# A change to a kernel

A Trainium2 kernel in Tile. Each change is traced through the code before it is run; then its result is given, and at the end why.

## The inputs

From the reference program:

~~~python
D_MODEL = 1024
BATCH = 1
SEQ = 512
DEPTH = 2
DEC_BATCH = 8
DEC_SEQ = 8
PAST_LEN = 1024
PAGE_SIZE = 128
N_EVEN = (DEPTH + 1) // 2
N_ODD = DEPTH // 2
A_WIDTH = D_MODEL // 2
CHUNK = 128
A_GROUPS = 4
A_GROUP_DIM = A_WIDTH // A_GROUPS
B_HEADS = 4
B_QK_DIM = 64
B_V_DIM = 2 * B_QK_DIM
B_WIDTH = B_HEADS * B_V_DIM
IN_EVEN_WIDTH = 2 * A_WIDTH + 2 * B_HEADS * 2 * B_QK_DIM + B_WIDTH
Q_BLOCK = 128
SCALE = B_QK_DIM ** -0.5
SSM_GROUP = 16
SSM_GROUPS = D_MODEL // SSM_GROUP
SSM_STATE = 64
D_FF = ((8 * D_MODEL // 3 + 255) // 256) * 256
EPS = 1e-6
kernel_name = 'hybrid_sgu_diffattn_s5_step'
_first_inputs = setup_inputs
_narrow_inputs = setup_inputs
~~~

The reference program's inputs, by name, type and shape:

~~~text
x_prompt: float32 [1, 512, 1024]
x_sample: float32 [8, 8, 1024]
cache_k: float32 [1, 80, 128, 4, 128]
cache_v: float32 [1, 80, 128, 4, 128]
page_table: int32 [8, 8]
state_ssm_re: float32 [1, 8, 64, 64]
state_ssm_im: float32 [1, 8, 64, 64]
norm_mix: float32 [2, 1024]
norm_ffn: float32 [2, 1024]
norm_final: float32 [1024]
w_in_even: float32 [1, 1024, 2560]
w_out_even: float32 [1, 1024, 1024]
sgu_norm: float32 [1, 512]
sgu_w: float32 [1, 4, 128, 128]
sgu_b: float32 [1, 4, 128]
lambda_q1: float32 [1, 64]
lambda_k1: float32 [1, 64]
lambda_q2: float32 [1, 64]
lambda_k2: float32 [1, 64]
attn_subln: float32 [1, 128]
ssm_a_re: float32 [1, 64, 64]
ssm_a_im: float32 [1, 64, 64]
ssm_log_dt: float32 [1, 64]
ssm_b_re: float32 [1, 64, 64, 16]
ssm_b_im: float32 [1, 64, 64, 16]
ssm_c_re: float32 [1, 64, 16, 64]
ssm_c_im: float32 [1, 64, 16, 64]
ssm_d: float32 [1, 1024]
w_glu: float32 [1, 1024, 2048]
b_glu: float32 [1, 2048]
w_ffn_in: float32 [2, 1024, 5632]
w_ffn_out: float32 [2, 2816, 1024]
~~~

## The kernel

This version passes the check below. Parts that the changes do not touch are left out, as marked.

~~~python
import math
from contextlib import ExitStack
import concourse.bass as bass
import concourse.tile as tile
from concourse import mybir
from concourse._compat import with_exitstack
from concourse.masks import make_identity
F32 = mybir.dt.float32
F32R = mybir.dt.float32r
I32 = mybir.dt.int32
AF = mybir.ActivationFunctionType
ALU = mybir.AluOpType
AX = mybir.AxisListType
P = 128
NT = 576
NP = 512
HF = 288
DM = 1024
KD = 8
FF = 2816
NF = 22
# ... lines 22 to 29 stand in the diff
        self.sides = []
    def add(self, gen, pace):
        s = [gen, pace, 0.0]
        self.sides.append(s)
        return s
    def tick(self, amount=1.0):
        for s in list(self.sides):
            s[2] += s[1] * amount
            while s[2] >= 1.0 and s in self.sides:
                s[2] -= 1.0
                self.step(s)
    def step(self, s):
        try:
# ... lines 43 to 48 stand in the diff
            for s in todo:
                if s in self.sides:
                    self.step(s)
@with_exitstack
def kernel_body(ctx, tc, I, O, stop=None, dbg=None):
    nc = tc.nc
    V, A, G, PE, SP = nc.vector, nc.scalar, nc.gpsimd, nc.tensor, nc.sync
    cp = ctx.enter_context(tc.tile_pool(name="cp", bufs=1))
    wr = ctx.enter_context(tc.tile_pool(name="wr", bufs=NWR))
    wh = ctx.enter_context(tc.tile_pool(name="wh", bufs=2))
    ring = ctx.enter_context(tc.tile_pool(name="ring", bufs=NR))
    ap = ctx.enter_context(tc.tile_pool(name="ap", bufs=NA))
    pg = ctx.enter_context(tc.tile_pool(name="pg", bufs=NPG))
# ... lines 62 to 67 left out
    def nm(s):
        cnt[0] += 1
        return f"{s}_{cnt[0]}"
    def blk(name, shape=(P, NT), dt=F32):
        return ring.tile(list(shape), dt, tag="ring", name=nm(name))
    def ablk(name, shape=(P, NT), dt=F32):
        return ap.tile(list(shape), dt, tag="ap", name=nm(name))
    def small(name, n, dt=F32):
        return sm.tile([P, n], dt, tag=f"sm{n}", name=nm(name))
    def bank(name, shape=(P, 512)):
        return ps.tile(list(shape), F32, tag="bank", name=nm(name))
    def mbank(name):
        return pm.tile([P, 512], F32, tag="mm", name=nm(name))
    def const(name, shape, dt=F32):
        return cp.tile(list(shape), dt, tag=name, name=name)
    def half(t, hf):
        return t[:, HF * hf:HF * hf + HF]
    def h2(t):
        return t.rearrange("p (h c) -> p h c", h=2)
    def f32(t):
        return t.bitcast(F32)
    drv = Driver()
    ident = const("ident", [P, P])
    make_identity(nc, ident)
# ... lines 92 to 98 stand in the diff
        r0 += n
    NV = r0
    vps = bank("vps")
# ... lines 102 to 109 stand in the diff
            n = P if i < 4 else 64
            src = I["x_prompt"][0, P * i:P * i + P] if i < 4 else I["x_sample"].rearrange("b t d -> (b t) d")
            xt[i][hf] = blk("xt", (P, 512))
            SP.dma_start(out=xt[i][hf][0:n], in_=src[:, 512 * hf:512 * hf + 512])
    def rsqrt(v, n, parts=P):
        ii = small("rsi", n, I32)[0:parts]
        V.tensor_scalar(ii, v.bitcast(I32), 1, None, op0=ALU.logical_shift_right)
# ... lines 117 to 130 left out
    def bcast_rows(rstd):
        pb = [bank("rbp"), bank("rbq")]
        rb = rp.tile([P, NT], F32, tag="rb", name=nm("rb"))
# ... lines 134 to 144 left out
    def split(src, scale=None):
        hi = blk("hi", dt=F32R)
        lo = blk("lo", dt=F32R)
        if scale is None:
            A.copy(hi, src)
            V.tensor_tensor(lo, src, f32(hi), op=ALU.subtract)
        else:
            A.activation(hi, src, AF.Copy, scale=scale)
            V.scalar_tensor_tensor(lo, src, scale, f32(hi), op0=ALU.mult, op1=ALU.subtract)
        return hi, lo
    units = []
    def unit(pairs, nk, body, key=None):
        units.append(dict(w=pairs, nk=nk, body=body))
# ... lines 158 to 167 left out
    def wsplit(raw, nk, o, lo_eng=None):
        hi = wh.tile([P, 8, P], F32R, tag="wh", name=nm("wh"))
        lo = wh.tile([P, 8, P], F32R, tag="wl", name=nm("wl"))
        src = raw[:, 0:nk, o:o + P]
# ... lines 172 to 174 left out
    def unit_mm(hl, xs, nk, evac, kmajor):
        hi, lo = hl
# ... lines 177 to 200 left out
    class Stream:
        def __init__(self):
# ... lines 203 to 205 left out
            self.done = 0
        def push(self, parts, nk, xs, evac, kmajor=False):
            ld = dict(load=parts, lnk=nk)
            for j in range(2):
                self.q.append(dict(ld=ld, j=j, nk=nk, xs=xs, evac=evac[j], km=kmajor and j == 0))
        def prefetch(self):
            while self.nl < len(self.q) and self.nl < self.done + 2 * NWR:
# ... lines 213 to 216 left out
            while self.nsp < len(self.q) and self.nsp < self.done + 2:
                u = self.q[self.nsp]
                u["hl"] = wsplit(u["ld"]["raw"], u["nk"], P * u["j"], G if self.nsp < 2 else None)
                self.nsp += 1
        def run(self, upto):
            while self.done < upto:
                self.prefetch()
                u = self.q[self.done]
                for _ in unit_mm(u["hl"], u["xs"], u["nk"], u["evac"], u["km"]):
                    drv.tick()
                self.done += 1
    W = Stream()
    w_in = I["w_in_even"][0]
    gx = [None] * KD
    qT = [None] * 4
    kT = [None] * 4
# ... lines 233 to 243 stand in the diff
               kmajor=(dst is qT and j == 0))
    for dst, c0 in ((qT, 1024), (kT, 1536), (vbT, 2048), (vT, 512), (uT, 0)):
        for j in range(2):
            push_in(dst, c0, j)
    W.prefetch()
    dX = [dp.tile([P, NT], F32, name=f"dX{k}") for k in range(KD)]
    ssq0 = small("ssq0", 10)
    V.memset(ssq0, 0.0)
    for hf in range(2):
        for i in range(5):
            n = P if i < 4 else 64
            junk = blk("junk", (P, 512))
            A.activation(junk[0:n], xt[i][hf][0:n], AF.Square, accum_out=ssq0[0:n, 2 * i + hf:2 * i + hf + 1])
    for k in range(KD):
        hf, c = k // 4, (k % 4) * P
        pa, pb = (bank("xT"), bank("xU")) if k % 2 == 0 else (mbank("xT"), bank("xU"))
        for i in range(4):
            PE.transpose(pa[:, P * i:P * i + P], xt[i][hf][:, c:c + P], ident)
        PE.transpose(pb[:, 0:64], xt[4][hf][0:64, c:c + P], ident[0:64, 0:64])
        hi = blk("gxh", dt=F32R)
        lo = blk("gxl", dt=F32R)
        x0 = blk("x")
        gk = g_mix0[:, k:k + 1]
        for pt, cs in ((pa, slice(0, NP)), (pb[:, 0:64], slice(NP, NT))):
            A.activation(hi[:, cs], pt, AF.Copy, scale=gk)
            V.scalar_tensor_tensor(lo[:, cs], pt, gk, f32(hi[:, cs]), op0=ALU.mult, op1=ALU.subtract)
            V.tensor_copy(x0[:, cs], pt)
        A.dma_start(out=dX[k], in_=x0)
        gx[k] = (hi, lo)
    class Stat0:
        rb = None
        def steps(self):
            yield
            s5 = small("s5", 5)
            V.tensor_reduce(s5, ssq0.rearrange("p (i h) -> p i h", h=2), axis=AX.X, op=ALU.add)
# ... lines 279 to 282 left out
        def start(self):
            self.gen = drv.add(self.steps(), 1.0)
        def need(self):
            if self.rb is None:
                drv.drain(self.gen)
# ... lines 288 to 290 left out
    def rows_out(srcT, h, po, smp):
        tp = bank("rows")
        for i in range(4):
            PE.transpose(tp[:, P * i:P * i + P], srcT[h][:, P * i:P * i + P], ident)
        tq = bank("rowt")
        PE.transpose(tq[0:64, 0:P], srcT[h][:, NP:NT], ident)
        t = blk("rows", (P, 4, P))
        A.copy(t, tp.rearrange("p (i d) -> p i d", i=4))
        V.tensor_copy(smp[:, h, :], tq[0:64, 0:P])
        SP.dma_start(out=po[0, 0].rearrange("(i p) h d -> h p i d", p=P)[h], in_=t)
        return t
# ... lines 302 to 307 stand in the diff
        V.tensor_copy(smp["kn"][:, h, :], kT[h][:, NP:NT])
# ... lines 309 to 323 stand in the diff
    A.dma_start(out=sub_b, in_=I["attn_subln"][0:1].partition_broadcast(P).rearrange("p o d -> p (o d)"))
    lamt = blk("lamt", (P, 256))
    for n, key in enumerate(("lambda_q1", "lambda_k1", "lambda_q2", "lambda_k2")):
        A.dma_start(out=lamt[:, 64 * n:64 * n + 64], in_=I[key][0:1].partition_broadcast(P).rearrange("p o d -> p (o d)"))
    sgw = blk("sgw", (P, 4, P))
    A.dma_start(out=sgw, in_=I["sgu_w"][0].rearrange("g t s -> t g s"))
    ptt = blk("ptt", (P, 64, 2), I32)
    A.dma_start(out=ptt, in_=I["page_table"].rearrange("a b -> (a b)").bitcast(I32)
                .rearrange("(n two) -> n two", two=2).partition_broadcast(P))
# ... lines 333 to 336 left out
    lams = const("lams", [P, 4])
    V.tensor_reduce(lams[:, 0:2], lamp.rearrange("p (a c) -> p a c", a=2), axis=AX.X, op=ALU.add)
    A.activation(lams[:, 0:2], lams[:, 0:2], AF.Exp)
    V.scalar_tensor_tensor(lams[:, 2:3], lams[:, 0:1], LAM0, lams[:, 1:2], op0=ALU.add, op1=ALU.subtract)
    V.tensor_scalar(lams[:, 3:4], lams[:, 2:3], -1.0, None, op0=ALU.mult)
    neglam = lams[:, 3:4]
    V.tensor_scalar(sub_b, sub_b, 1.0 - LAM0, None, op0=ALU.mult)
    cmask = const("cmask", [P, P])
    G.memset(cmask, 0.0)
    G.affine_select(out=cmask, in_=cmask, compare_op=ALU.is_ge, fill=-1e30, base=0, pattern=[[-1, P]], channel_multiplier=1)
    wps = bank("wps")
    for g in range(4):
        PE.transpose(wps[:, P * g:P * g + P], sgw[:, g, :], ident)
    WT = blk("WT", (P, 4, P))
    A.copy(WT, wps.rearrange("p (g t) -> p g t", g=4))
    G.affine_select(out=WT, in_=WT, compare_op=ALU.is_ge, fill=0.0, base=0, pattern=[[0, 4], [1, P]], channel_multiplier=-1)
# ... lines 353 to 367 left out
    G.iota(coli, pattern=[[1, P]], base=0, channel_multiplier=0)
# ... lines 369 to 379 left out
    G.iota(mtmp2[:, 0:112], pattern=[[0, 14], [1, 8]], base=0, channel_multiplier=0)
# ... lines 381 to 384 left out
    V.tensor_scalar(maskw.rearrange("p a b -> p (a b)"), maskw.rearrange("p a b -> p (a b)"), 1.0, 1e30,
                    op0=ALU.subtract, op1=ALU.mult)
    pidx = const("pidx", [P, 64], I32)
    V.scalar_tensor_tensor(pidx, ptt[:, :, 0], P, ri[:, 0:1].to_broadcast([P, 64]), op0=ALU.mult, op1=ALU.add)
    bmask = const("bmask", [64, 8, 8])
    bm1 = small("bm1", P, I32)
    G.iota(bm1[0:64, 0:64], pattern=[[1, 8], [0, 8]], base=0, channel_multiplier=0)
# ... lines 392 to 397 left out
    V.tensor_scalar(bmask.rearrange("p a b -> p (a b)"), bm4[0:64, 0:64], bm3[0:64, 0:1], None, op0=ALU.is_equal)
    w8 = blk("w8", (8, 4, 8, 8))
    V.tensor_copy(w8, WT[0:8, :, 0:8].unsqueeze(2).to_broadcast([8, 4, 8, 8]))
    r8 = const("r8", [8, 8, 8])
    V.tensor_copy(r8, ident[0:8, 0:8].unsqueeze(1).to_broadcast([8, 8, 8]))
    bps = bank("bps")
    PE.matmul(bps[0:64, 0:256], lhsT=r8.rearrange("p a b -> p (a b)"), rhs=w8.rearrange("p g a b -> p (g a b)"), start=True, stop=True)
# ... lines 405 to 412 stand in the diff
            es = []
            sums = small("sums", 2)
            for e in range(2):
                sp = bank("S")
                PE.matmul(sp[:, 0:n], lhsT=qT[h][64 * e:64 * e + 64, P * i:P * i + P],
                          rhs=kT[h][64 * e:64 * e + 64, 0:n], start=True, stop=True)
                V.tensor_tensor(sp[:, n - P:n], sp[:, n - P:n], cmask, op=ALU.add)
                m = small("m", 1)
                V.reduce_max(m, sp[:, 0:n], axis=AX.X)
# ... lines 422 to 424 left out
                A.activation(p[:, 0:n], sp[:, 0:n], AF.Exp, bias=nmx, scale=0.125, accum_out=sums[:, e:e + 1])
                es.append(p)
            return es, sums
        def weights(i, es, sums):
# ... lines 429 to 434 left out
            tp = bank("AT")
            for j in range(i + 1):
                PE.transpose(tp[:, P * j:P * j + P], es[0][:, P * j:P * j + P], ident)
            at = blk("at", (P, 512))
            A.copy(at[:, 0:n], tp[:, 0:n])
            return at
        def values(h, i, at, o):
            op = bank("O")
            for j in range(i + 1):
                PE.matmul(op[:, 0:P], lhsT=at[:, P * j:P * j + P], rhs=Vh[h][:, j, :],
                          start=(j == 0), stop=(j == i))
            V.tensor_copy(o[:, P * i:P * i + P], op[:, 0:P])
        def normed(h, o):
            sq = blk("osq", (P, 512))
            G.tensor_tensor(sq, o, o, op=ALU.mult)
            ss = small("oss", 4)
            V.tensor_reduce(ss, sq.rearrange("p (i d) -> p i d", i=4), axis=AX.X, op=ALU.add)
            r = rstd_from(ss, 4, P)
            o4 = o.rearrange("p (i d) -> p i d", i=4)
            V.tensor_tensor(o4, o4, sub_b.unsqueeze(1).to_broadcast([P, 4, P]), op=ALU.mult)
            V.tensor_tensor(o4, o4, r.unsqueeze(2).to_broadcast([P, 4, P]), op=ALU.mult)
        def out(h, o):
# ... lines 457 to 464 stand in the diff
            if t < len(todo):
                pr[t] = probs(*todo[t])
                yield
            if 0 <= t - 1 < len(todo):
                at[t - 1] = weights(todo[t - 1][1], *pr.pop(t - 1))
                yield
            if 0 <= t - 2 < len(todo):
# ... lines 472 to 477 stand in the diff
                yield
            if 0 <= t - 4 < len(todo) and todo[t - 4][1] == 3:
                h = todo[t - 4][0]
                out(h, o.pop(h))
                yield
    def sample_attn():
        Qz = [ablk("Qz", (P, 2, NB, 32)) for _ in range(2)]
        for t in Qz:
            G.memset(t, 0.0)
        for h in range(4):
            for e in range(2):
                for par in range(2):
                    dst = Qz[h // 2][64 * e:64 * e + 64, h % 2, :, 16 * par + 8 * e:16 * par + 8 * e + 8]
                    dst = dst.rearrange("p (bp two) q -> p bp two q", two=2)[:, :, par, :]
                    src = qT[h][64 * e:64 * e + 64, NP:NT].rearrange("p (bp two q) -> p bp two q", two=2, q=8)[:, :, par, :]
                    V.tensor_copy(dst, src)
        OS = [ablk("OS", (P, 4, P)) for _ in range(2)]
        atn = ablk("atn", (64, 4, 80))
# ... lines 496 to 535 stand in the diff
            for b2 in range(2):
                for h in range(4):
                    PE.matmul(sp[32 * h:32 * h + 32, 0:64], lhsT=Qz[h // 2][:, h % 2, 2 * bp + b2, :], rhs=kn[:, h, :],
                              start=(b2 == 0), stop=(b2 == 1), tile_position=(0, 32 * h))
            sn = small("sn", 64)
            V.tensor_tensor(sn, sp[:, 0:64], maskw[:, 6 - 2 * bp:14 - 2 * bp, :].rearrange("p a b -> p (a b)"), op=ALU.add)
            V.reduce_max(mx[:, 2:3], sn, axis=AX.X)
            nmx = small("nmx", 1)
            V.reduce_max(nmx, mx, axis=AX.X)
            V.tensor_scalar(nmx, nmx, -0.125, None, op0=ALU.mult)
            sums = small("ssum", 3)
            for c in range(2):
                A.activation(S[c], S[c], AF.Exp, bias=nmx, scale=0.125, accum_out=sums[:, c:c + 1])
            A.activation(sn, sn, AF.Exp, bias=nmx, scale=0.125, accum_out=sums[:, 2:3])
            yield
            st = small("st", 1)
            V.tensor_reduce(st, sums, axis=AX.X, op=ALU.add)
            rc = small("src", 1)
            V.reciprocal(rc, st)
            V.tensor_tensor(rc, rc, sgn, op=ALU.mult)
            C = small("C", 64)
            V.tensor_scalar(C, csel, rc, None, op0=ALU.mult)
            yield
            tp = bank("satp")
            for c in range(8):
# ... lines 561 to 658 stand in the diff
        def __init__(self):
            self.acc = rp.tile([P, 640], F32, tag="acc", name=nm("acc"))
            G.memset(self.acc[:, NT:640], 0.0)
            self.n = 0
            self.rb = None
            self.gen = None
        def add(self, x):
            if self.n == 0:
                A.activation(self.acc[:, 0:NT], x, AF.Square)
            else:
                q = blk("sq")
                A.activation(q, x, AF.Square)
                G.tensor_tensor(self.acc[:, 0:NT], self.acc[:, 0:NT], q, op=ALU.add)
            self.n += 1
        def tm(self):
            pb = bank("ssq")
            for i in range(5):
                PE.matmul(pb[:, i:i + 1], lhsT=self.acc[:, P * i:P * i + P], rhs=ones[:, 0:1], start=True, stop=True)
            return rstd_from(pb[:, 0:5], 5, DM)
# ... lines 678 to 683 left out
        def start(self):
            self.gen = drv.add(self.steps(), 1.0)
        def need(self):
            if self.rb is None:
                drv.drain(self.gen)
# ... lines 689 to 700 left out
    def ev_o(m):
        def f(hf, pt):
# ... lines 703 to 708 left out
            gx1[m] = split(x1[m], g_ffn0[:, m:m + 1])
            st1.add(x1[m])
        return f
    xs_a, xs_o = [None] * 4, [None] * 4
    for mp in range(4):
        W.push([(w_out, 0, 256 * mp, 256)], 4, xs_a, [ev_a(2 * mp), ev_a(2 * mp + 1)])
    for mp in range(4):
        W.push([(w_out, 4, 256 * mp, 256)], 4, xs_o, [ev_o(2 * mp), ev_o(2 * mp + 1)])
    def side(gen, pace):
# ... lines 718 to 739 stand in the diff
        tc.keep_in_program_order(SP.dma_start(out=xa[m], in_=dX[m]))
# ... lines 741 to 748 stand in the diff
            dbg(f"aoh{j}", ao[j][0])
            dbg(f"aol{j}", ao[j][1])
    if stop == "p2":
        return
    W.run(36)
    if stop == "p3":
# ... lines 755 to 757 left out
    def push_ffn(l, gx, stat, xin, ev_last):
        wi, wo = I["w_ffn_in"][l], I["w_ffn_out"][l]
        cur = list(xin)
        nxt = {}
        for pi, (f0, nf) in enumerate(FPARTS):
            hs = [None] * nf
            sg = {}
            def ev_gate(f, sg=sg):
                def fn(hf, pt):
                    if hf == 0:
                        sg[f] = blk("tg")
                    t = sg[f]
# ... lines 770 to 773 left out
            def ev_up(f, hs=hs, sg=sg):
                def fn(hf, pt):
# ... lines 776 to 779 left out
                    if hf == 1:
                        V.tensor_tensor(t, t, sg.pop(f), op=ALU.mult)
                        hs[f] = split(t)
# ... lines 783 to 796 left out
            for f in range(nf):
                W.push([(wi, 0, P * (f0 + f), P), (wi, 0, FF + P * (f0 + f), P)], KD, gx, [ev_gate(f), ev_up(f)], kmajor=(f0 + f == 0))
            for mp in range(4):
                W.push([(wo, f0, 256 * mp, 256)], nf, hs, [ev(2 * mp), ev(2 * mp + 1)])
    dG = [dp.tile([P, 8, P], F32, name=f"dG{k}") for k in range(KD)]
    dF = [dp.tile([P, 8, P], F32, name=f"dF{k}") for k in range(KD)]
    dZ = [dp.tile([8, 16, 240], F32, name=f"dZ{k}") for k in range(KD)]
# ... lines 804 to 810 stand in the diff
        V.tensor_scalar(dst, dst, MAGIC, None, op0=ALU.subtract)
    def expf(dst, src):
        n = 64
        xb = ablk("exb", (P, 9, 64))
        xi = iter(range(9))
        def small(name, n, dt=F32):
            t = xb[:, next(xi), :]
            return t if dt == F32 else t.bitcast(dt)
        x = small("ex", n)
        V.tensor_scalar(x, src, -87.0, 88.0, op0=ALU.max, op1=ALU.min)
# ... lines 821 to 829 left out
        V.tensor_scalar(p, p, 1.0, None, op0=ALU.add)
        qi = small("eqi", n, I32)
        V.tensor_scalar(qi, q, 127.0, None, op0=ALU.add)
        V.tensor_scalar(qi, qi, 23, None, op0=ALU.logical_shift_left)
        V.tensor_tensor(dst, p, qi.bitcast(F32), op=ALU.mult)
    def sincos(sd, cd, th):
        n = 64
        xb = [ablk("scb", (P, 9, 64)) for _ in range(2)]
# ... lines 838 to 854 left out
        V.tensor_tensor(sn, sn, m, op=ALU.mult)
# ... lines 856 to 858 left out
        V.tensor_tensor(z, r, r, op=ALU.mult)
        t = small("stt", n)
        V.tensor_scalar(t, z, -1.9515295891e-4, 8.3321608736e-3, op0=ALU.mult, op1=ALU.add)
        V.tensor_tensor(t, t, z, op=ALU.mult)
        V.scalar_tensor_tensor(t, t, -1.6666654611e-1, z, op0=ALU.add, op1=ALU.mult)
        si = small("ssi", n)
        V.scalar_tensor_tensor(si, t, 1.0, r, op0=ALU.add, op1=ALU.mult)
        u = small("suu", n)
        V.tensor_scalar(u, z, 2.443315711809948e-5, -1.388731625493765e-3, op0=ALU.mult, op1=ALU.add)
        V.tensor_tensor(u, u, z, op=ALU.mult)
# ... lines 869 to 871 left out
        V.tensor_scalar(ci, u, 1.0, None, op0=ALU.add)
        w = small("sww", n)
        V.tensor_tensor(sd, si, cn, op=ALU.mult)
        V.tensor_tensor(w, ci, sn, op=ALU.mult)
        V.tensor_tensor(sd, sd, w, op=ALU.add)
        w2 = small("sw2", n)
        V.tensor_tensor(cd, ci, cn, op=ALU.mult)
        V.tensor_tensor(w2, si, sn, op=ALU.mult)
        V.tensor_tensor(cd, cd, w2, op=ALU.subtract)
# ... lines 881 to 889 left out
    def s5_prep():
# ... lines 891 to 894 left out
        A.dma_start(out=ast[:, 3, 0:1], in_=I["ssm_log_dt"][0].unsqueeze(1))
# ... lines 896 to 905 left out
        tp = bank("aT")
# ... lines 907 to 912 left out
        V.tensor_tensor(th, aim, dt, op=ALU.mult)
        V.tensor_tensor(t0, are, dt, op=ALU.mult)
# ... lines 915 to 926 left out
        for lo, n, by in ((1, 1, 1), (1, 2, 2), (1, 4, 4)):
# ... lines 928 to 933 left out
        V.tensor_tensor(t0, are, are, op=ALU.mult)
        V.tensor_tensor(t1, aim, aim, op=ALU.mult)
        V.tensor_tensor(t0, t0, t1, op=ALU.add)
        V.reciprocal(t1, t0)
        V.tensor_scalar(t2, PU[0][:, 1, :], 1.0, None, op0=ALU.subtract)
        V.tensor_tensor(t0, t2, are, op=ALU.mult)
        V.tensor_tensor(t3, PU[1][:, 1, :], aim, op=ALU.mult)
        V.tensor_tensor(t0, t0, t3, op=ALU.add)
        V.tensor_tensor(fr, t0, t1, op=ALU.mult)
        V.tensor_tensor(t0, PU[1][:, 1, :], are, op=ALU.mult)
        V.tensor_tensor(t3, t2, aim, op=ALU.mult)
        V.tensor_tensor(t0, t0, t3, op=ALU.subtract)
        V.tensor_tensor(fi, t0, t1, op=ALU.mult)
        V.tensor_tensor(e8, er, er, op=ALU.mult)
        V.tensor_tensor(e8, e8, e8, op=ALU.mult)
        V.tensor_tensor(e8, e8, e8, op=ALU.mult)
# ... lines 950 to 982 left out
        for kk in range(4):
            tb = [ablk("tab", (P, 8, 64)) for _ in range(2)]
            G.memset(tb[0][:, :, 0:1], 1.0)
            G.memset(tb[1][:, :, 0:1], 0.0)
            for i in range(6):
                n = 1 << i
                tmp = [c[:, 0:8 * n].rearrange("p (a n) -> p a n", a=8) for c in ct]
                bw = [wp[c][:, i, 8 * kk:8 * kk + 8].unsqueeze(2).to_broadcast([P, 8, n]) for c in range(2)]
                cmul(G, tb[0][:, :, n:2 * n], tb[1][:, :, n:2 * n], tb[0][:, :, 0:n], tb[1][:, :, 0:n], bw[0], bw[1], tmp)
                yield
            for c in range(2):
                SP.dma_start(out=dT[kk][:, c, :], in_=tb[c].rearrange("p a n -> p (a n)"))
        def load_bc(hf):
            br = ablk("braw", (P, 32, 16))
            for c, key in enumerate(("ssm_b_re", "ssm_b_im")):
                SP.dma_start(out=br[64 * c:64 * c + 64], in_=I[key][0, 32 * hf:32 * hf + 32].rearrange("g p c -> p g c"))
            cs_ = ablk("cst", (P, 4, P))
            for c, key in enumerate(("ssm_c_re", "ssm_c_im")):
                SP.dma_start(out=cs_[:, :, 64 * c:64 * c + 64],
                             in_=I[key][0, 32 * hf:32 * hf + 32].rearrange("(k g) c p -> (g c) k p", k=4))
            return br, cs_
        dq = ablk("dq", (P, KD, 2, 16))
        for q in range(4):
            A.dma_start(out=dq[32 * q:32 * q + 32],
                        in_=I["ssm_d"][0].rearrange("(k par pr c) -> pr k par c", k=8, par=2, pr=4)[q].partition_broadcast(32))
# ... lines 1008 to 1014 stand in the diff
        for q in range(1, 4):
            V.tensor_copy(eye16[32 * q:32 * q + 32, :], ident[0:32, 0:16])
        dq3 = dq.rearrange("p k par c -> p (k par) c")
        V.tensor_tensor(dq3, dq3, eye16.unsqueeze(1).to_broadcast([P, 16, 16]), op=ALU.mult)
        for k in range(KD):
            if k % 4 == 0:
# ... lines 1021 to 1023 left out
            pk = ablk("pk", (P, 4, 8, 16))
            by0, tt, Cx, Cy = (pk[:, c] for c in range(4))
            pb = ablk("pb", (P, 17, 16))
            Bx, By = pb[:, 0:9], pb[:, 9:17]
            V.tensor_scalar(by0[0:64], br[64:128], -1.0, None, op0=ALU.mult)
            V.tensor_copy(by0[64:128], br[0:64])
            frb = fr[:, g0:g0 + 8].unsqueeze(2).to_broadcast([P, 8, 16])
            fib = fi[:, g0:g0 + 8].unsqueeze(2).to_broadcast([P, 8, 16])
# ... lines 1032 to 1037 left out
            tp = bank("cT")
            PE.transpose(tp[:, 0:P], cst[:, k % 4, :], ident)
# ... lines 1040 to 1046 left out
            for hh in range(2):
                gs = slice(g0 + 4 * hh, g0 + 4 * hh + 4)
                js = slice(4 * hh, 4 * hh + 4)
                def outer(E1, E2, nd, X, Y, PWr, PWi, name):
# ... lines 1051 to 1055 left out
                    E2.tensor_tensor(t, Y[:, js, :].unsqueeze(2).to_broadcast(sh),
                                     PWi[:, 0:nd, gs].rearrange("p d g -> p g d").unsqueeze(3).to_broadcast(sh), op=ALU.mult)
                    V.tensor_tensor(f, f, t, op=ALU.add)
                    return f
                f = outer(V, G, 9, Cx, Cy, PU[0], PU[1], "Fn")
                SP.dma_start(out=dF[k][:, js, :], in_=f[:, :, 1:9, :].rearrange("p g d c -> p g (d c)"))
                gn = outer(V, G, 8, Bx, By, PU[0], PU[1], "Gn")
                yield
                for q in range(4):
                    j = 4 * hh + q
                    PE.matmul(kp[32 * q:32 * q + 32, hh, :], lhsT=Bx[:, j:j + 2, :].rearrange("p g c -> p (g c)"),
                              rhs=f[:, q, 0:8, :].rearrange("p d c -> p (d c)"), start=True, stop=True, tile_position=(0, 32 * q))
                tp = bank("gT")
                for q in range(4):
                    PE.transpose(tp[:, P * q:P * q + P], gn[:, q, :, :].rearrange("p d c -> p (d c)"), ident)
                gt = ablk("gt", (P, 4, P))
                A.copy(gt, tp.rearrange("p (g c) -> p g c", g=4))
                SP.dma_start(out=dG[k][:, js, :], in_=gt)
                yield
            kr = ablk("kr", (P, 2, P))
            A.copy(kr, kp)
            V.tensor_tensor(kr[:, :, 0:16], kr[:, :, 0:16], dq[:, k, :, :], op=ALU.add)
            for q in range(4):
                SP.dma_start(out=dZ[k].rearrange("(par pr) c n -> pr c par n", par=2)[q][:, :, 112:240], in_=kr[32 * q:32 * q + 16])
            yield
            for t in range(8):
                SP.dma_start(out=dL[k][16 * t:16 * t + 16], in_=dZ[k][:, :, 16 * t:16 * t + P].rearrange("g c n -> c g n"))
            yield
# ... lines 1084 to 1092 stand in the diff
        n = x2[m]
        V.tensor_tensor(half(n, hf), pt, half(xold, hf), op=ALU.add)
        if hf == 0:
            return
        xg = blk("xg")
        A.activation(xg, n, AF.Copy, scale=g_mix1[:, m:m + 1])
        st2.add(n)
        drv.add(u_steps(m, xg), 1.0)
    def u_steps(m, xg):
# ... lines 1102 to 1104 left out
        for hf in range(2):
            tp = bank("uT1")
            for t in range(4):
                tau = 7 - 4 * hf - t
                PE.transpose(tp[0:NCH, P * t:P * t + P], xg[:, NCH * tau:NCH * tau + NCH], ident)
            src = tp[0:NCH].rearrange("p (t j c) -> p j t c", t=4, j=8)
            for jh in range(2):
                V.tensor_copy(Tm[jh][:, :, 4 * hf:4 * hf + 4, :], src[:, 4 * jh:4 * jh + 4])
        yield
        u = blk("U", (P, 8, NCH))
        for jh in range(2):
            tp = bank("uT2")
            for q in range(4):
                PE.transpose(tp[:, NCH * q:NCH * q + NCH], Tm[jh][:, q, :, :].rearrange("p t c -> p (t c)"), ident[0:NCH, 0:NCH])
            A.copy(u[:, 4 * jh:4 * jh + 4, :], tp[:, 0:HF].rearrange("p (q n) -> p q n", q=4))
        U[m] = u
    n0 = len(W.q)
    push_ffn(0, gx1, st1, x1, ev_x2)
    st1.start()
    W.run(n0 + 4)
    prep = drv.add(s5_prep(), 0.4)
    W.run(len(W.q))
    drv.drain()
    if stop == "p4":
# ... lines 1129 to 1141 stand in the diff
    n0 = len(W.q)
    st3 = Stat()
    zs = {}
    def ev_z2(m):
        def f(hf, pt):
            if hf == 0:
                zs[m] = blk("z2")
            A.activation(half(zs[m], hf), pt, AF.Sigmoid, bias=b_glu[:, 8 + m:9 + m])
        return f
    def ev_z1(m):
        def f(hf, pt):
            t = zs[m]
            V.scalar_tensor_tensor(half(t, hf), pt, b_glu[:, m:m + 1], half(t, hf), op0=ALU.add, op1=ALU.mult)
# ... lines 1155 to 1157 left out
            V.tensor_tensor(x3[m], x2[m], zs.pop(m), op=ALU.add)
            gx3[m] = split(x3[m], g_ffn1[:, m:m + 1])
            st3.add(x3[m])
        return f
    for m in range(KD):
        W.push([(I["w_glu"][0], 0, DM + P * m, P), (I["w_glu"][0], 0, P * m, P)], KD, yg, [ev_z2(m), ev_z1(m)], kmajor=(m == 0))
    tabs = {}
    par = {}
    def s5_load(k):
        def pair(src, name):
# ... lines 1168 to 1180 left out
    def s5_v(k):
        u = U[k]
        V.tensor_tensor(u, u, ru.unsqueeze(1).to_broadcast([P, 8, NCH]), op=ALU.mult)
        gk = par[k][0]
        vp = [mbank("vp") for _ in range(2)]
# ... lines 1186 to 1229 left out
    def s5_y(k, x2k):
# ... lines 1231 to 1237 left out
        for jh in range(2):
            src = yp[jh][0:NCH].rearrange("p (j t c) -> p t j c", j=4, t=8)
# ... lines 1240 to 1244 left out
        for hf in range(2):
# ... lines 1246 to 1252 left out
    vts, xs_, yss = {}, {}, {}
# ... lines 1254 to 1278 left out
        V.tensor_tensor(t1, t1, vs, op=ALU.add)
# ... lines 1280 to 1288 left out
        tp = bank("sendT")
# ... lines 1290 to 1295 left out
        tp = bank("finT")
# ... lines 1297 to 1302 left out
    if stop == "p5":
        drv.drain()
        return
    W.run(len(W.q))
    if stop == "p6":
        drv.drain()
# ... lines 1309 to 1314 left out
    def fin_steps(m, xg):
        yield
        yield
        tp, tq = bank("foT"), bank("foS")
# ... lines 1319 to 1335 left out
        A.activation(xg, n, AF.Copy, scale=g_fin[:, m:m + 1])
# ... lines 1337 to 1341 left out
    drv.drain()
# ... lines 1343 to 1349 left out
        SP.dma_start(out=O[0][0].rearrange("(i p) d -> p i d", p=P)[:, :, P * m:P * m + P], in_=yo[m])
    for hf in range(2):
        V.tensor_scalar(yso[hf], yso[hf], r4[0:64, 4:5], None, op0=ALU.mult)
        SP.dma_start(out=O[1].rearrange("b t d -> (b t) d")[:, 512 * hf:512 * hf + 512], in_=yso[hf].rearrange("p a c -> p (a c)"))
# ... lines 1354 to 1366 left out
def kernel(**inputs):
# ... lines 1368 to 1374 left out
    for name in _INS:
        a = _np.ascontiguousarray(inputs[name])
        if a.dtype.kind in "iu":
            a = a.astype(_np.int64)
        arrays[f"in_{name}_dram"] = a
        args.append(nc.dram_tensor(f"in_{name}_dram", a.shape, _mybir.dt.from_np(a.dtype), kind="ExternalInput").ap())
    for i, (shape, dtype) in enumerate(_OUTS):
        dt = _mybir.dt.from_np(_np.dtype(dtype))
        args.append(nc.dram_tensor(f"out_{i}_dram", shape, dt, kind="ExternalOutput").ap())
# ... lines 1384 to 1387 left out
~~~

## The check

Each version is built for the chip and then run in the instruction-level simulator with its race detector on. The run must end, and the outputs must be finite and agree with the reference within bounds. A version can fail by a data race, a semaphore race, a deadlock, NaN or inf, wrong values, a read of memory that it has not written, or a refusal by the build. The simulator fills memory that was never written with NaN and refuses most reads of bytes that still belong to an earlier tile. Tile gives a tile its slot at its first write; tiles of one tag take their slots in the order in which the code first writes them, while other ready work may be reordered; a deadlock over slots is found when the kernel is built.

## Change 1, to the kernel above

~~~diff
--- before.py
+++ after.py
@@ -22,8 +22,8 @@
 EPS = 1e-6
 NB = 8
 NCH = 72
-NR, NA, NPG, NWR = 42, 19, 6, 2
-SP0, SP1 = 1.4, 1.2
+NR, NA, NPG, NWR = 44, 19, 6, 2
+SP0, SP1, SP2, SP3 = 1.9, 1.0, 1.0, 1.0
 FPARTS = ((0, 6), (6, 6), (12, 6), (18, 4))
 class Driver:
     def __init__(self):
@@ -43,6 +43,9 @@
             next(s[0])
         except StopIteration:
             self.sides.remove(s)
+    def until(self, which):
+        while which in self.sides:
+            self.tick()
     def drain(self, *which):
         todo = [s for s in self.sides if not which or s in which]
         while any(s in self.sides for s in todo):
@@ -92,7 +95,8 @@
     ones = const("ones", [P, P])
     G.memset(ones, 1.0)
     vstage = blk("vstage", (P, 512))
-    vecs = [(I["norm_mix"], 16), (I["norm_ffn"], 16), (I["norm_final"].unsqueeze(0), 8), (I["b_glu"], 16)]
+    vecs = [(I["norm_mix"], 16), (I["norm_ffn"], 16), (I["norm_final"].unsqueeze(0), 8), (I["b_glu"], 16),
+            (I["sgu_norm"], 4)]
     r0 = 0
     for v, n in vecs:
         A.dma_start(out=vstage[r0:r0 + n, 0:P], in_=v.rearrange("l (k p) -> (l k) p", p=P))
@@ -102,8 +106,8 @@
     PE.transpose(vps[:, 0:NV], vstage[0:NV, 0:P], ident[0:NV, 0:NV])
     gcol = const("gcol", [P, NV])
     V.tensor_copy(gcol, vps[:, 0:NV])
-    g_mix0, g_mix1, g_ffn0, g_ffn1, g_fin, b_glu = (gcol[:, o:o + n] for o, n in
-                                                    ((0, 8), (8, 8), (16, 8), (24, 8), (32, 8), (40, 16)))
+    g_mix0, g_mix1, g_ffn0, g_ffn1, g_fin, b_glu, g_sgu = (gcol[:, o:o + n] for o, n in
+                                                    ((0, 8), (8, 8), (16, 8), (24, 8), (32, 8), (40, 16), (56, 4)))
     xt = [[None, None] for _ in range(5)]
     for hf in range(2):
         for i in range(5):
@@ -233,11 +237,14 @@
     vbT = [None] * 4
     vT = [None] * 4
     uT = [None] * 4
+    after = {}
     def ev_scaled(dst, i):
         def f(hf, pt):
             if hf == 0:
                 dst[i] = blk("proj")
             V.tensor_tensor(half(dst[i], hf), pt, half(st0.need(), hf), op=ALU.mult)
+            if hf == 1 and id(dst) in after:
+                drv.add(after[id(dst)](i), 1.0)
         return f
     def push_in(dst, c0, j):
         W.push([(w_in, 0, c0 + 256 * j, 256)], KD, gx, [ev_scaled(dst, 2 * j), ev_scaled(dst, 2 * j + 1)],
@@ -302,6 +309,7 @@
     Vh = [None] * 4
     smp = {}
     def krows(h):
+        yield
         if h == 0:
             smp["kn"] = ablk("kn", (P, 4, 64))
             smp["ks"] = ablk("ks", (64, 4, P))
@@ -309,15 +317,17 @@
         rows_out(kT, h, O[2], smp["ks"])
         if h == 3:
             SP.dma_start(out=O[4][0].rearrange("b t h d -> (b t) h d"), in_=smp["ks"])
+            smp["kdone"] = True
     def vrows(h):
+        yield
         if h == 0:
             smp["Vs"] = ablk("Vs", (64, 4, P))
         Vh[h] = rows_out(vbT, h, O[3], smp["Vs"])
         if h == 3:
             SP.dma_start(out=O[5][0].rearrange("b t h d -> (b t) h d"), in_=smp["Vs"])
             smp["done"] = True
-    sgn_b = blk("sgn_b", (P, 512))
-    A.dma_start(out=sgn_b, in_=I["sgu_norm"][0:1].partition_broadcast(P).rearrange("p o d -> p (o d)"))
+    after[id(kT)] = krows
+    after[id(vbT)] = vrows
     sb_b = blk("sb_b", (P, 4, P))
     A.dma_start(out=sb_b, in_=I["sgu_b"][0:1].partition_broadcast(P).rearrange("p o g t -> p (o g) t"))
     sub_b = const("sub_b", [P, P])
@@ -405,8 +415,21 @@
     BD = blk("BD", (64, 4, 64))
     V.tensor_tensor(BD, bps[0:64, 0:256].rearrange("p (g c) -> p g c", g=4),
                     bmask.rearrange("p a b -> p (a b)").unsqueeze(1).to_broadcast([64, 4, 64]), op=ALU.mult)
-    oT = [None] * 4
     ao = [None] * 8
+    def split_to(h, cols, src):
+        if ao[4 + h] is None:
+            ao[4 + h] = (blk("hi", dt=F32R), blk("lo", dt=F32R))
+        hi, lo = (t[:, cols] for t in ao[4 + h])
+        if cols.start:
+            hi, lo = (t.rearrange("p (bp two q) -> p bp two q", bp=2, two=2) for t in (hi, lo))
+            for b2 in range(2):
+                sv = src.rearrange("p (bp two c) -> p bp two c", bp=2, two=2)[:, :, b2, 32 * h + 8 * b2:32 * h + 8 * b2 + 8]
+                V.tensor_copy(hi[:, :, b2, :], sv)
+                V.tensor_tensor(lo[:, :, b2, :], sv, f32(hi[:, :, b2, :]), op=ALU.subtract)
+        else:
+            A.copy(hi, src)
+            V.tensor_tensor(lo, src, f32(hi), op=ALU.subtract)
+        return ao[4 + h]
     def prompt_attn(heads):
         def probs(h, i):
             n = P * (i + 1)
@@ -457,8 +480,7 @@
             tp = bank("oTp")
             for i in range(4):
                 PE.transpose(tp[:, P * i:P * i + P], o[:, P * i:P * i + P], ident)
-            oT[h] = blk("oT")
-            A.copy(oT[h][:, 0:NP], tp)
+            ao[4 + h] = split_to(h, slice(0, NP), tp)
         todo = [(h, i) for h in heads for i in range(4)]
         pr, at, o = {}, {}, {}
         for t in range(len(todo) + 6):
@@ -472,6 +494,8 @@
                 h, i = todo[t - 2]
                 if i == 0:
                     o[h] = blk("o", (P, 512))
+                while Vh[h] is None:
+                    yield
                 values(h, i, at.pop(t - 2), o[h])
                 if i == 3:
                     normed(h, o[h])
@@ -496,40 +520,60 @@
         G.memset(atn, 0.0)
         ckr = I["cache_k"][0].rearrange("n t h d -> (n t) (h d)")
         cvr = I["cache_v"][0].rearrange("n t h d -> (n t) (h d)")
-        def gather(src, b, j, name):
-            t = pg.tile([P, 512], F32, tag="pg", name=nm(name))
+        def gather(src, b, j):
+            t = pg.tile([P, 512], F32, tag="pg", name=nm("pg"))
             G.indirect_dma_start(out=t, out_offset=None, in_=src,
                                  in_offset=bass.IndirectOffsetOnAxis(ap=pidx[:, 8 * b + j:8 * b + j + 1], axis=0))
             return t
-        for bp in range(4):
+        order = [("K", 0), ("K", 1), ("V", 0), ("K", 2), ("V", 1), ("K", 3), ("V", 2), ("V", 3)]
+        todo = []
+        for kind, bp in order:
+            if kind == "K":
+                todo += [(ckr, 2 * bp + b2, 4 * c + j) for c in range(2) for j in range(4) for b2 in range(2)]
+            else:
+                todo += [(cvr, 2 * bp + b2, j) for b2 in range(2) for j in range(8)]
+        ahead = []
+        def page():
+            while todo and len(ahead) < NPG - 1:
+                ahead.append(gather(*todo.pop(0)))
+            return ahead.pop(0)
+        sc, at, side_ = {}, {}, []
+        def side_step():
+            if side_:
+                try:
+                    next(side_[0])
+                except StopIteration:
+                    side_.pop(0)
+        def keys(bp):
             S = []
             mx = small("mx", 3)
             for c in range(2):
                 sp = bank("ssc")
-                for b2 in range(2):
-                    b = 2 * bp + b2
-                    pages = [gather(ckr, b, 4 * c + j, "kpg") for j in range(4)]
-                    KT = []
-                    for h in range(4):
+                for j in range(4):
+                    for b2 in range(2):
+                        pgt = page()
                         tp = bank("ktp")
-                        for j in range(4):
-                            PE.transpose(tp[:, P * j:P * j + P], pages[j][:, P * h:P * h + P], ident)
+                        for h in range(4):
+                            PE.transpose(tp[:, P * h:P * h + P], pgt[:, P * h:P * h + P], ident)
                         kt = ablk("kt", (P, 512))
-                        if h % 2 == 0:
+                        if b2 == 0:
                             A.copy(kt, tp)
                         else:
                             V.tensor_copy(kt, tp)
-                        KT.append(kt)
                         yield
-                    for h in range(4):
-                        PE.matmul(sp[32 * h:32 * h + 32, :], lhsT=Qz[h // 2][:, h % 2, b, :], rhs=KT[h],
-                                  start=(b2 == 0), stop=(b2 == 1), tile_position=(0, 32 * h))
-                    yield
+                        for h in range(4):
+                            PE.matmul(sp[32 * h:32 * h + 32, P * j:P * j + P], lhsT=Qz[h // 2][:, h % 2, 2 * bp + b2, :],
+                                      rhs=kt[:, P * h:P * h + P], start=(b2 == 0), stop=(b2 == 1), tile_position=(0, 32 * h))
+                    side_step()
                 V.reduce_max(mx[:, c:c + 1], sp, axis=AX.X)
                 s = ablk("S", (P, 512))
                 A.copy(s, sp)
                 S.append(s)
-            while kT[3] is None or "kn" not in smp:
+            sc[bp] = (S, mx)
+            side_.append(soft(bp))
+        def soft(bp):
+            S, mx = sc.pop(bp)
+            while "kdone" not in smp:
                 yield
             kn = smp["kn"]
             sp = bank("ssn")
@@ -561,98 +605,130 @@
                 PE.matmul(tp[:, 64 * c:64 * c + 64], lhsT=S[c // 4][:, P * (c % 4):P * (c % 4) + P], rhs=C, start=True, stop=True)
                 if c == 3:
                     yield
-            at = ablk("sat")
-            G.memset(at[:, 512:528], 0.0)
-            A.copy(at[:, 0:512], tp)
+            w = ablk("sat")
+            G.memset(w[:, 512:528], 0.0)
+            A.copy(w[:, 0:512], tp)
+            at[bp] = w
             tp = bank("satn")
             PE.matmul(tp[0:64, 0:64], lhsT=sn, rhs=C, start=True, stop=True)
             V.tensor_copy(atn[:, bp, 0:64], tp[0:64, 0:64])
-            yield
+        def values(bp):
+            while bp not in at:
+                side_step()
+                yield
+            w = at.pop(bp)
             for b2 in range(2):
                 b = 2 * bp + b2
                 ob = bank("so")
                 for j in range(8):
-                    vp = gather(cvr, b, j, "vpg")
+                    vp = page()
                     for h in range(4):
-                        PE.matmul(ob[32 * h:32 * h + 32, 0:P], lhsT=at[:, 64 * j + 16 * h:64 * j + 16 * h + 32],
+                        PE.matmul(ob[32 * h:32 * h + 32, 0:P], lhsT=w[:, 64 * j + 16 * h:64 * j + 16 * h + 32],
                                   rhs=vp[:, P * h:P * h + P], start=(j == 0), stop=(j == 7), tile_position=(0, 32 * h))
                     if j % 2 == 1:
-                        yield
+                        side_step()
+                    yield
                 A.copy(OS[b // 4][:, b % 4, :], ob[:, 0:P])
+            if bp % 2 == 1:
+                side_.append(finish(bp // 2))
+        def finish(n):
+            while "done" not in smp:
                 yield
-        while "done" not in smp:
-            yield
-        Vs = smp["Vs"]
-        for n in range(2):
+            o = OS[n]
             ob = bank("son")
             for j in range(4):
                 b = 4 * n + j
                 for h in range(4):
                     PE.matmul(ob[32 * h:32 * h + 32, P * j:P * j + P], lhsT=atn[:, b // 2, 16 * h:16 * h + 32],
-                              rhs=Vs[:, h, :], start=True, stop=True, tile_position=(0, 32 * h))
-            V.tensor_tensor(OS[n].rearrange("p a b -> p (a b)"), OS[n].rearrange("p a b -> p (a b)"), ob, op=ALU.add)
-            yield
-        for o in OS:
+                              rhs=smp["Vs"][:, h, :], start=True, stop=True, tile_position=(0, 32 * h))
+                if j == 1:
+                    yield
+            V.tensor_tensor(o.rearrange("p a b -> p (a b)"), o.rearrange("p a b -> p (a b)"), ob, op=ALU.add)
+            yield
             sq = ablk("osq", (P, 4, P))
             G.tensor_tensor(sq, o, o, op=ALU.mult)
             ss = small("oss", 4)
             V.tensor_reduce(ss, sq, axis=AX.X, op=ALU.add)
+            G.tensor_tensor(o, o, sub_b.unsqueeze(1).to_broadcast([P, 4, P]), op=ALU.mult)
             r = rstd_from(ss, 4, P)
-            G.tensor_tensor(o, o, sub_b.unsqueeze(1).to_broadcast([P, 4, P]), op=ALU.mult)
             V.tensor_tensor(o, o, r.unsqueeze(2).to_broadcast([P, 4, P]), op=ALU.mult)
             yield
-        while oT[3] is None:
-            yield
-        for n, o in enumerate(OS):
+            yield
             tp = bank("soT")
             for j in range(4):
                 PE.transpose(tp[:, P * j:P * j + P], o[:, j, :], ident)
             for h in range(4):
-                for b2 in range(2):
-                    src = tp.rearrange("p (bp two c) -> p bp two c", bp=2, two=2)[:, :, b2, 32 * h + 8 * b2:32 * h + 8 * b2 + 8]
-                    dst = oT[h][:, NP + 32 * n:NP + 32 * n + 32].rearrange("p (bp two q) -> p bp two q", bp=2, two=2)[:, :, b2, :]
-                    V.tensor_copy(dst, src)
+                split_to(h, slice(NP + 32 * n, NP + 32 * n + 32), tp)
+        for kind, bp in order:
+            yield from (keys if kind == "K" else values)(bp)
+        while side_:
+            side_step()
             yield
     vn = []
+    vsp = []
+    def v_rows(f):
+        if f == 0:
+            vsp.append(blk("vns", (64, 4, P)))
+            vsp.append(bank("vss"))
+        yield
+        gv = vT[f]
+        A.activation(gv, gv, AF.Gelu_apprx_tanh)
+        sq = blk("vsq")
+        A.activation(sq, gv, AF.Square)
+        yield
+        yield
+        tp, tq = bank("vtm"), bank("vts")
+        for i in range(4):
+            PE.transpose(tp[:, P * i:P * i + P], gv[:, P * i:P * i + P], ident)
+        PE.transpose(tq[0:64, 0:P], gv[:, NP:NT], ident)
+        for i in range(5):
+            n = P if i < 4 else 64
+            PE.matmul(vsp[1][0:n, 8 * f + i:8 * f + i + 1], lhsT=sq[:, P * i:P * i + n], rhs=ones[:, 0:1], start=True, stop=True)
+        t = blk("vn", (P, 4, P))
+        V.tensor_copy(t, tp.rearrange("p (i d) -> p i d", i=4))
+        A.copy(vsp[0][:, f, :], tq[0:64, 0:P])
+        vn.append(t)
     def v_norm():
-        gv = vT
-        for f in range(4):
-            A.activation(gv[f], vT[f], AF.Gelu_apprx_tanh)
+        while len(vn) < 4:
+            yield
         ss = small("vss", 5)
         V.memset(ss, 0.0)
-        for i in range(5):
-            n = P if i < 4 else 64
-            tp = bank("vtm")
-            for f in range(4):
-                PE.transpose(tp[0:n, P * f:P * f + P], gv[f][:, P * i:P * i + n], ident)
-            t = blk("vn", (P, 512))
-            V.tensor_copy(t[0:n], tp[0:n])
-            junk = blk("junk", (P, 512))
-            A.activation(junk[0:n], tp[0:n], AF.Square, accum_out=ss[0:n, i:i + 1])
-            vn.append(t)
-            yield
+        V.tensor_reduce(ss[:, 0:4], vsp[1][:, 0:32].rearrange("p (f i) -> p i f", f=4)[:, 0:4], axis=AX.X, op=ALU.add)
+        V.tensor_reduce(ss[0:64, 4:5], vsp[1][0:64, 0:32].rearrange("p (f i) -> p i f", f=4)[:, 4:5], axis=AX.X, op=ALU.add)
         r = rstd_from(ss, 5, 512)
-        for i in range(5):
-            n = P if i < 4 else 64
-            V.scalar_tensor_tensor(vn[i][0:n], vn[i][0:n], r[0:n, i:i + 1], sgn_b[0:n], op0=ALU.mult, op1=ALU.mult)
-            yield
-        SP.dma_start(out=O[6][0].rearrange("b t d -> (b t) d"), in_=vn[4][0:64])
-    def sgu():
+        V.tensor_scalar(vsp[0], vsp[0], r[0:64, 4:5], None, op0=ALU.mult)
+        for f in range(4):
+            V.tensor_tensor(vn[f], vn[f], r[:, 0:4].unsqueeze(2).to_broadcast([P, 4, P]), op=ALU.mult)
+            yield
+        yield from mix()
+        sgn_b = blk("sgn_b", (64, 512))
+        A.dma_start(out=sgn_b, in_=I["sgu_norm"][0:1].partition_broadcast(64).rearrange("p o d -> p (o d)"))
+        V.tensor_tensor(sgn_b, sgn_b, vsp[0].rearrange("p f d -> p (f d)"), op=ALU.mult)
+        SP.dma_start(out=O[6][0].rearrange("b t d -> (b t) d"), in_=sgn_b)
+    after[id(vT)] = v_rows
+    mixed = [None] * 4
+    def mix():
         for g in range(4):
-            u = uT[g]
-            A.activation(u, u, AF.Gelu_apprx_tanh)
             pa, pb = bank("sg"), bank("sh")
             for i in range(4):
-                PE.matmul(pa[:, P * i:P * i + P], lhsT=vn[i][:, P * g:P * g + P], rhs=WT[:, g, :], start=True, stop=True)
-            PE.matmul(pb[:, 0:64], lhsT=vn[4][0:64, P * g:P * g + P], rhs=BD[:, g, :], start=True, stop=True)
+                PE.matmul(pa[:, P * i:P * i + P], lhsT=vn[g][:, i, :], rhs=WT[:, g, :], start=True, stop=True)
+            PE.matmul(pb[:, 0:64], lhsT=vsp[0][:, g, :], rhs=BD[:, g, :], start=True, stop=True)
             t = blk("sgt")
-            V.tensor_tensor(t[:, 0:NP].rearrange("p (n t) -> p n t", n=4), pa.rearrange("p (n t) -> p n t", n=4),
-                            sb_b[:, g, :].unsqueeze(1).to_broadcast([P, 4, P]), op=ALU.add)
-            V.tensor_tensor(t[:, NP:NT].rearrange("p (n t) -> p n t", n=8), pb[:, 0:64].rearrange("p (n t) -> p n t", n=8),
-                            sb_b[:, g, 0:8].unsqueeze(1).to_broadcast([P, 8, 8]), op=ALU.add)
-            V.tensor_tensor(t, t, u, op=ALU.mult)
-            ao[g] = split(t)
-            yield
+            sg = g_sgu[:, g:g + 1]
+            V.scalar_tensor_tensor(t[:, 0:NP].rearrange("p (n t) -> p n t", n=4), pa.rearrange("p (n t) -> p n t", n=4), sg,
+                                   sb_b[:, g, :].unsqueeze(1).to_broadcast([P, 4, P]), op0=ALU.mult, op1=ALU.add)
+            V.scalar_tensor_tensor(t[:, NP:NT].rearrange("p (n t) -> p n t", n=8), pb[:, 0:64].rearrange("p (n t) -> p n t", n=8), sg,
+                                   sb_b[:, g, 0:8].unsqueeze(1).to_broadcast([P, 8, 8]), op0=ALU.mult, op1=ALU.add)
+            mixed[g] = t
+            yield
+    def gate(g):
+        while mixed[g] is None:
+            yield
+        u, t = uT[g], mixed[g]
+        A.activation(u, u, AF.Gelu_apprx_tanh)
+        V.tensor_tensor(t, t, u, op=ALU.mult)
+        ao[g] = split(t)
+    after[id(uT)] = gate
     def nat_view(t):
         return t.rearrange("p (h n t) -> p h n t", h=2, t=8)
     class Stat:
@@ -718,22 +794,13 @@
         return drv.add(gen, pace)
     W.run(4)
     samp = side(sample_attn(), SP0)
-    W.run(8)
-    for h in range(4):
-        krows(h)
     W.run(10)
-    for h in (0, 1):
-        vrows(h)
     pat = side(prompt_attn((0, 1, 2, 3)), SP1)
-    W.run(12)
-    for h in (2, 3):
-        vrows(h)
     W.run(16)
-    vno = side(v_norm(), 0.5)
+    vno = side(v_norm(), SP2)
     W.run(20)
-    drv.drain(vno)
-    sg = side(sgu(), 1.0)
-    drv.drain(sg)
+    while None in ao[0:4]:
+        drv.tick()
     xs_a[:] = ao[0:4]
     for m in range(KD):
         xa[m] = blk("xa")
@@ -741,8 +808,6 @@
         if m % 2 == 1:
             W.run(20 + m + 1)
     drv.drain()
-    for h in range(4):
-        ao[4 + h] = split(oT[h])
     xs_o[:] = ao[4:8]
     if dbg and stop == "p2":
         for j in range(8):
@@ -804,7 +869,7 @@
     dL = [dp.tile([P, 8, P], F32, name=f"dL{k}") for k in range(KD)]
     dT = [dp.tile([P, 2, 512], F32, name=f"dT{k}") for k in range(4)]
     pp8 = const("pp8", [P, 3, 32])
-    x2i = const("x2i", [P, NB, 64])
+    s5c = {}
     MAGIC = 12582912.0
     def rnd(dst, src, scale):
         V.tensor_scalar(dst, src, scale, MAGIC, op0=ALU.mult, op1=ALU.add)
@@ -1008,7 +1073,8 @@
         tp = bank("s0T")
         for i in range(4):
             PE.transpose(tp[:, P * i:P * i + P], s0st[:, i, :], ident)
-        V.tensor_copy(x2i.rearrange("p b g -> p (b g)"), tp)
+        s5c["x2i"] = ablk("x2i", (P, NB, 64))
+        V.tensor_copy(s5c["x2i"].rearrange("p b g -> p (b g)"), tp)
         yield
         eye16 = ablk("eye16", (P, 16))
         V.tensor_copy(eye16, ident[:, 0:16])
@@ -1084,9 +1150,6 @@
     x2 = [None] * KD
     U = [None] * KD
     st2 = Stat()
-    win = const("win", [P, 240])
-    G.memset(win, 0.0)
-    G.memset(win[:, 112:128], 1.0)
     def ev_x2(m, hf, pt, xold):
         if hf == 0:
             x2[m] = newx()
@@ -1129,13 +1192,17 @@
         for j in range(8):
             dbg(f"x{j}", x2[j])
         return
+    win = blk("win", (P, 240))
+    V.memset(win, 0.0)
+    V.memset(win[:, 112:128], 1.0)
     rp_ps = bank("ru")
     for t in range(8):
         PE.matmul(rp_ps[:, 0:NCH], lhsT=win[:, 16 * t:16 * t + P], rhs=st2.acc[:, NCH * t:NCH * t + NCH],
                   start=(t == 0), stop=(t == 7))
     ru = rstd_from(rp_ps[:, 0:NCH], NCH, DM)
     fin = const("fin", [P, 64])
-    vs = const("vs", [P, 2, 32, 8])
+    vs = ablk("vs", (P, 2, 32, 8))
+    x2i = s5c["x2i"]
     yg = [None] * KD
     x3 = [None] * KD
     gx3 = [None] * KD
~~~

### Trace

1. The hunks in order.
 - Constants: ring 42 to 44 slots; side paces 1.9 and 1.0.
 - `Driver.until`: added.
 - `vecs`: 4 rows of `sgu_norm`, read through `g_sgu = gcol[:, 56:60]`.
 - `ev_scaled`: adds a side generator through `after`.
 - `krows`, `vrows`: become generators; `sgn_b` moves.
 - `split_to`: replaces `oT`, writing F32R tiles `ao[4+h]` in parts.
 - `prompt_attn`: waits on `Vh[h]`.
 - `sample_attn`: page order, `keys`, `soft`, `values`, `finish`; tags ap, pg, bank, sm3.
 - `v_rows`, `v_norm`, `mix`, `gate`: new SGU path with a long-lived bank `vss`.
 - Run schedule: drains replaced by a tick loop.
 - `x2i`, `vs`: from const to tag ap; `win` to tag ring.

2. Space. Two ring slots add 2*2304 = 4608 B. Leaving const: x2i 8*64*4 = 2048, vs 2*32*8*4 = 2048, win 960, together 5056. `gcol` adds 16. The net is -432 B before padding.

3. `vecs`. Rows are 16+16+8+16 = 56, then 512/128 = 4, so NV = 60 within 128 partitions. Column 56+g holds gain channels 128g..128g+127 on partitions. The mix output has channel on partitions, so `pa * sg + sb_b` equals putting the gain on v before the token mixing. Closed.

4. Does `after` resolve in time? Its entries are set before `W.run(4)`, and evacuation looks them up at run time. The lists stay alive, so the ids are stable. `krows(h)` needs `kT[h]`, whose second half is written just before `drv.add`. `krows(0)` enters before `krows(1)` with equal step counts, so `smp["kn"]` exists first. `kdone` follows the fourth head. The call comes from the main path, so no generator re-enters itself.

5. Page order. `todo` for K is c, j, b2; `keys` consumes c, j, b2. For V it is b2, j, and `values` consumes b2, j. The bp order is the same list. `page()` fills `ahead` to 5 and pops one, so at most 5 pages are live in 6 slots. The previous page's readers are emitted before the next call. Closed.

6. Accumulation in `ssc`. For j=0: b2=0 has `start=True` at columns 0:128 of quadrant h, then b2=1 adds there. Only afterwards does j=1 start at 128:256; j=3 ends at 512. The Trainium skill's PSUM page says a first matmul clears bits over the bank in its quadrant but not data. Could a start fall between a pair? Per quadrant the sequence is start, add, start, add, so none does. `kt[:, P*h:P*h+P]` is head h's transposed page, matching `Qz[h // 2][:, h % 2, 2 * bp + b2, :]`.

7. Side queue. K0 and K1 queue soft(0) and soft(1). values(0) loops with `side_step` until `at[0]`, which needs `kdone`, set after unit 8 while main goes on. finish(0) precedes soft(3) in the queue and waits for `done`, set after unit 12. values(3) needs soft(3), so it waits behind that, but main does not wait for samp there. atn rows for bp 0,1 exist before finish(0); those for 2,3 before finish(1). No cycle.

8. Slots of tag ap in the sample path: Qz 2, OS 2, atn, kn, ks, Vs make 8; two waiting S pairs 4; sat up to 2; kt 1; osq 1. That is about 16 of 19. Tag sm3 holds up to two waiting `mx` plus `ssum`; its bufs line is left out.

9. `split_to`. Prompt: `slice(0, NP)` takes the else branch, 512 columns. Sample: starts 512 and 544, width 32, as 2x2x8; source column is 128*(2*bp+b2) + 32h + 8*b2. That is the removed copy's indexing. The two halves cover 512:576, so all 576 columns are written before `xs_o[:] = ao[4:8]` after `drv.drain()`. Whichever side comes first creates the pair. One PSUM input and one SBUF input is legal for VectorE.

10. SGU sums. `vss` columns are 8f+i, written for i=0..3 on 128 partitions and i=4 on 64. The reads are `[:, 0:4]` of the full view and `[0:64] ... [:, 4:5]`, exactly the written ones. Each is a single start/stop matmul, so cleared bits lose nothing. `ss` is zeroed, so partitions 64:128 of column 4 are defined. `vns` is written for all four f before scaling, because `while len(vn) < 4` waits. The append order is f order.

11. Mix and gate. `lhsT=vn[g][:, i, :]` is [token, channel] and rhs `WT[:, g, :]`; sample uses `vsp[0][:, g, :]` [64,128] with BD [64,64]. `gate` waits for `mixed[g]`, set by v_norm, which is a side. Then `while None in ao[0:4]` ends once the four gates run. `O[6]` gets v*r*gain on 64 rows, as before.

12. PSUM banks held across yields: `vss`, one of `ssc`/`so`, one of `satp`/`son`. Transients add two (`vtm`,`vts` or `sg`,`sh`), so 5. The pool's bufs line is left out; `mbank` needs two of eight, so up to six can remain.

13. Ring pressure: finish(0) now creates those of the eight `ao[4:8]` tiles that do not exist yet, perhaps while prompt attention is early. Ticks per unit are left out. The old code ran values of head 2 at pat step 31 and needed `Vh[2]` from unit 12, after starting at unit 10 with pace 1.2. So 2*1.2*X < 31 and X < 13. Taking X = 8: kdone near tick 34 after unit 4, V1 ends near samp step 116, done near tick 66, the splits near tick 72 (unit 13). pat is then at step 24, t=8. Assuming the softmax `p` is a ring tile, live are gx 16, q/k of heads 2,3 4, Vh 3, p and at 5, o 1, ao 8, vT 1, sb_b/WT/BD 3: 41.

14. Near tick 80, t=11: gx 16, q/k 4, Vh 2, p and at 5, o 2, ao 8, three fixed, vn/vT/vns 3: 43 of 44. At tick 84: 16+2+2+5+1+8+3 with vn, vns, gv, vsq, t 5 makes 42. It fits narrowly. A smaller X would shift pat later and could overflow, which could be a build deadlock; the hidden `unit_mm` and `p` lines settle it.

15. Later ring: once gx ends, 16 slots return; ao 16 plus xa 8 leave 20 for the rest of attention. `mix` swaps vn for t and `gate` swaps u,t for hi,lo, so neither leaves the count higher once it is done.

16. `x2i` is written in `s5_prep`, drained before `x2i = s5c["x2i"]`. It pins one ap slot from there on, and `vs` another in the S5 phase. Most ap users there are left out, so that count cannot be formed. `win` is set by two VectorE memsets before its matmuls read it, through tile dependencies.

17. Weighing. No index, legality or ordering fault appears. The only possible failure found is a slot deadlock in ring (43 of 44 by estimate), or in ap during s5. The riskiest new access is the early `split_to` from `finish`, closed by its `if ao[4 + h] is None` creation and by 44 ring slots. The forecast is a pass, with deadlock as the main alternative.

Verdict before the run: it passes the check (chance of passing: 72 in 100).

### Result

The version passed the check.

## Why change 1 passed

A near version read memory that it had not written, or went out of bounds:

~~~text
RuntimeError: Attempt to read data for sbuf tensor kn_183_955 (id: 156) accessed memory that's uninitialized
~~~

From that version to this one:

~~~diff
--- before.py
+++ after.py
@@ -318,4 +318,5 @@
         if h == 3:
             SP.dma_start(out=O[4][0].rearrange("b t h d -> (b t) h d"), in_=smp["ks"])
+            smp["kdone"] = True
     def vrows(h):
         yield
@@ -573,5 +574,5 @@
         def soft(bp):
             S, mx = sc.pop(bp)
-            while "kn" not in smp or kT[3] is None:
+            while "kdone" not in smp:
                 yield
             kn = smp["kn"]
~~~

The weak place is the read of `kn[:, h, :]` for all four heads in `soft`. `krows` is now a generator added by `ev_scaled` after a head's second half, and it yields before `V.tensor_copy(smp["kn"][:, h, :], kT[h][:, NP:NT])`.

The near version waited on `"kn" not in smp or kT[3] is None`. `kn` enters `smp` at head 0. `kT[3]` becomes non-None at `dst[i] = blk("proj")`, when hf is 0, before `krows(3)` is even added. A `soft` step between that moment and the copy traces a matmul reading a part of `kn` with no write before it in the trace, so Tile has no write to order it after. The message names `kn_183_955` as uninitialized. It names neither head nor instruction; likely the read is head 3's in the `ssn` matmuls.

This version sets `smp["kdone"] = True` after head 3's copy and waits on that. The side generators start in head order with equal pace and steps, so heads 0 to 2 are written by then. In the kernel before the change, the main path called `krows(h)` for all heads after `W.run(8)` with no tick between, so the old wait sufficed there.

The rule is the check's refusal of unwritten memory, shown by the message; the write order comes from the code.

On a chip. No chip run of this version is shown, and a pass in the simulator leaves that open.

The trace in hindsight. The forecast was right. Step 4 decided it for `kn`: head order, and "`kdone` follows the fourth head". Step 7 used `kdone` only against a cycle, and no step examined the weaker condition that it replaced, so the risk was closed in substance but not named.

The counts in steps 2, 3, 7 and 9 recompute, as do the sums in 13 and 14.

Steps 8, 12, 13, 14 and 16 rested on left-out lines; "Taking X = 8" and the five `p` and `at` tiles were guesses. The pass settles that no slot deadlock occurs in ring, ap, sm3 or the banks. It does not confirm 43 of 44.

To carry over. When a helper that fills a shared tile piece by piece becomes a yielding side generator, check that every reader comes in the trace after the last piece that it reads is written, by a flag set after that piece, by the generators' order or by `drv.drain()`, and does not rest on the tile's existence or on its source having been created.
